# A change to a kernel

A Trainium2 kernel in Tile. Each change is traced through the code before it is run; then its result is given, and at the end why.

## The reference

~~~python
import numpy as np
def setup_inputs():
    B, S, N, D = (16, 4096, 2048, 512)
    return {'x': np.random.randn(B, S, D).astype(np.float32), 'indices': np.sort(np.stack([np.random.choice(S, N, replace=False) for _ in range(B)]), axis=1).astype(np.int64), 'w': np.random.randn(D, D).astype(np.float32)}
def reference(x, indices, w):
    B, S, D = x.shape
    N = indices.shape[1]
    b_idx = np.arange(B)[:, None]
    gathered = x[b_idx, indices, :].copy()
    cs = np.cumsum(gathered, axis=1)
    return np.matmul(cs, w).astype(np.float32)
import numpy as _np_drawn
_drawn = setup_inputs
def setup_inputs():
    _np_drawn.random.seed(137565180)
    return _drawn()
~~~

## The kernel

This version passes the check below.

~~~python
from contextlib import ExitStack
import concourse.bass as bass
import concourse.tile as tile
from concourse import bass_utils, mybir
from concourse.masks import make_identity
from concourse._compat import with_exitstack
P = 128
FP32 = mybir.dt.float32
FP16 = mybir.dt.float16
U32 = mybir.dt.uint32
@with_exitstack
def kernel_body(
    ctx: ExitStack,
    tc: tile.TileContext,
    x: bass.AP,
    indices: bass.AP,
    w: bass.AP,
    out: bass.AP,
):
    nc = tc.nc
    B, S, D = x.shape
    N = indices.shape[1]
    R = 2
    Q = P // R
    DC = D // P
    NT = N // P
    T = B * NT
    FIRST = 2
    AHEAD = 44
    assert D == 512 and N % (R * P) == 0 and T % P == 0
    x_flat = x.rearrange("b s d -> (b s) d")
    const = ctx.enter_context(tc.tile_pool(name="const", bufs=1))
    gp = ctx.enter_context(tc.tile_pool(name="gp", bufs=AHEAD + 4))
    csp = ctx.enter_context(tc.tile_pool(name="csp", bufs=5))
    outp = ctx.enter_context(tc.tile_pool(name="outp", bufs=10))
    psA = ctx.enter_context(tc.tile_pool(name="psA", bufs=3, space=bass.MemoryType.PSUM))
    psB = ctx.enter_context(tc.tile_pool(name="psB", bufs=5, space=bass.MemoryType.PSUM))
    ctx.enter_context(tc.manual_schedule())
    idx_first = const.tile([P, FIRST, 2], U32)
    with nc.allow_non_contiguous_dma(reason="a few indices, one per partition"):
        nc.sync.dma_start(
            out=idx_first[:],
            in_=indices[0, 0 : FIRST * P].bitcast(U32).rearrange("(t p w) -> p t w", p=P, w=2),
        )
    KI = T // P
    idx_rows = indices.bitcast(U32).rearrange("b (t q) -> (b t) q", q=2 * P)
    idx64 = const.tile([P, KI, 2 * P], U32)
    for k in range(KI):
        nc.sync.dma_start(out=idx64[:, k, :], in_=idx_rows[k * P : (k + 1) * P, :])
    w32 = const.tile([P, DC, D], FP32)
    nc.sync.dma_start(out=w32[:], in_=w.rearrange("(c p) d -> p c d", p=P))
    ut = const.tile([P, R, Q], FP16)
    nc.gpsimd.memset(ut[:], 1.0)
    nc.gpsimd.affine_select(
        out=ut[:],
        in_=ut[:],
        compare_op=mybir.AluOpType.is_ge,
        fill=0.0,
        base=0,
        pattern=[[1, R], [R, Q]],
        channel_multiplier=-1,
    )
    ident = const.tile([P, P], FP32)
    make_identity(nc, ident[:])
    idxf = const.tile([P, KI, P], FP32)
    idxg = const.tile([P, KI, P], U32)
    w16 = const.tile([P, DC, D], FP16)
    g16s, cst, obs = {}, {}, {}
    def gather(t):
        g16s[t] = gp.tile([P, D], FP16, name="g16")
        ap = idx_first[:, t, 0:1] if t < FIRST else idxg[:, t // P, t % P : t % P + 1]
        nc.gpsimd.indirect_dma_start(
            out=g16s[t][:],
            out_offset=None,
            in_=x_flat,
            in_offset=bass.IndirectOffsetOnAxis(ap=ap, axis=0),
            element_offset=(t // NT) * S * D,
        )
    def cumsum_tile(t):
        g, r = divmod(t, R)
        if r == 0:
            cst[g] = csp.tile([P, DC, R, P], FP16, name="csT")
        csT = cst[g]
        g16 = g16s.pop(t)
        pa = psA.tile([P, DC, R, Q], FP32, name="pa")
        for c in range(DC):
            nc.tensor.matmul(
                out=pa[:, c],
                lhsT=g16[:, c * P : (c + 1) * P],
                rhs=ut[:],
                start=(c == 0),
                stop=(c == DC - 1),
            )
        dst = csT[:, :, :, r * Q : (r + 1) * Q]
        if t % NT == 0:
            nc.vector.tensor_copy(out=dst, in_=pa[:])
            return
        if r == 0:
            last = cst[g - 1][:, :, R - 1, P - 1 : P]
        else:
            last = csT[:, :, R - 1, r * Q - 1 : r * Q]
        nc.vector.tensor_tensor(
            out=dst,
            in0=pa[:],
            in1=last.unsqueeze(2).broadcast_to([P, DC, R, Q]),
            op=mybir.AluOpType.add,
        )
    def project_tile(t):
        g, r = divmod(t, R)
        if r == 0:
            obs[g] = outp.tile([P, R, D], FP32, name="ob")
        csT = cst[g]
        pb = psB.tile([P, D], FP32, name="pb")
        for c in range(DC):
            nc.tensor.matmul(
                out=pb[:],
                lhsT=csT[:, c, r, :],
                rhs=w16[:, c, :],
                start=(c == 0),
                stop=(c == DC - 1),
            )
        nc.scalar.copy(out=obs[g][:, r, :], in_=pb[:])
        if r == R - 1:
            b, h = divmod(g, NT // R)
            dst = out[b, h * R * P : (h + 1) * R * P, :].rearrange("(p j) d -> p j d", j=R)
            nc.sync.dma_start(out=dst, in_=obs.pop(g)[:])
    for t in range(FIRST):
        gather(t)
    for k in range(KI):
        nc.vector.tensor_copy(out=idxf[:, k, :], in_=idx64[:, k, 0::2])
        idx_ps = psB.tile([P, P], FP32, name="idx_ps", tag="pb")
        nc.tensor.transpose(out=idx_ps[:], in_=idxf[:, k, :], identity=ident[:])
        nc.vector.tensor_copy(out=idxg[:, k, :], in_=idx_ps[:])
    for t in range(FIRST, AHEAD):
        gather(t)
    nc.scalar.copy(out=w16[:], in_=w32[:])
    LAG = R
    for t in range(T + LAG):
        if t + AHEAD < T:
            gather(t + AHEAD)
        if t < T:
            cumsum_tile(t)
        if t >= LAG:
            project_tile(t - LAG)
_INS = ['x', 'indices', 'w']
_OUTS = [((16, 2048, 512), 'float32')]
def kernel(**inputs):
    import numpy as _np
    import concourse.bacc as _bacc
    import concourse.tile as _tile
    from concourse import mybir as _mybir
    from concourse.bass_utils import run_bass_kernel_spmd as _run
    nc = _bacc.Bacc("TRN2", target_bir_lowering=False, num_devices=1)
    arrays, args = {}, []
    for name in _INS:
        a = _np.ascontiguousarray(inputs[name])
        if a.dtype.kind in "iu":
            a = a.astype(_np.int64)
        arrays[f"in_{name}_dram"] = a
        args.append(nc.dram_tensor(f"in_{name}_dram", a.shape, _mybir.dt.from_np(a.dtype), kind="ExternalInput").ap())
    for i, (shape, dtype) in enumerate(_OUTS):
        dt = _mybir.dt.from_np(_np.dtype(dtype))
        args.append(nc.dram_tensor(f"out_{i}_dram", shape, dt, kind="ExternalOutput").ap())
    with _tile.TileContext(nc) as tc:
        kernel_body(tc, *args)
    r = _run(nc, [arrays], core_ids=[0])
    got = tuple(r.results[0][f"out_{i}_dram"] for i in range(len(_OUTS)))
    return got[0]
~~~

## The check

Each version is built for the chip and then run in the instruction-level simulator with its race detector on. The run must end, and the outputs must be finite and agree with the reference within bounds. A version can fail by a data race, a semaphore race, a deadlock, NaN or inf, wrong values, a read of memory that it has not written, or a refusal by the build. The simulator fills memory that was never written with NaN and refuses most reads of bytes that still belong to an earlier tile. Tile gives a tile its slot at its first write; tiles of one tag take their slots in the order in which the code first writes them, while other ready work may be reordered; a deadlock over slots is found when the kernel is built.

## Change 1, to the kernel above

~~~diff
--- before.py
+++ after.py
@@ -2,12 +2,19 @@
 import concourse.bass as bass
 import concourse.tile as tile
 from concourse import bass_utils, mybir
-from concourse.masks import make_identity
 from concourse._compat import with_exitstack
 P = 128
 FP32 = mybir.dt.float32
 FP16 = mybir.dt.float16
 U32 = mybir.dt.uint32
+class Lane:
+    def __init__(self, eng):
+        self.eng = eng
+        self.seen = {}
+    def need(self, sem, value):
+        if value > 0 and self.seen.get(sem.num, 0) < value:
+            self.eng.wait_ge(sem, value)
+            self.seen[sem.num] = value
 @with_exitstack
 def kernel_body(
     ctx: ExitStack,
@@ -25,32 +32,145 @@
     DC = D // P
     NT = N // P
     T = B * NT
-    FIRST = 2
-    AHEAD = 44
+    G = T // R
+    GB = NT // R
+    KI = T // P
+    FIRST = R
+    NG = 16
+    NA = 4
+    NB = 2
+    NC = 4
+    NO = 8
+    AH = 2
     assert D == 512 and N % (R * P) == 0 and T % P == 0
     x_flat = x.rearrange("b s d -> (b s) d")
     const = ctx.enter_context(tc.tile_pool(name="const", bufs=1))
-    gp = ctx.enter_context(tc.tile_pool(name="gp", bufs=AHEAD + 4))
-    csp = ctx.enter_context(tc.tile_pool(name="csp", bufs=5))
-    outp = ctx.enter_context(tc.tile_pool(name="outp", bufs=10))
-    psA = ctx.enter_context(tc.tile_pool(name="psA", bufs=3, space=bass.MemoryType.PSUM))
-    psB = ctx.enter_context(tc.tile_pool(name="psB", bufs=5, space=bass.MemoryType.PSUM))
-    ctx.enter_context(tc.manual_schedule())
+    ps = ctx.enter_context(tc.tile_pool(name="ps", bufs=1, space=bass.MemoryType.PSUM))
     idx_first = const.tile([P, FIRST, 2], U32)
+    idx64 = const.tile([P, KI, 2 * P], U32)
+    idxf = const.tile([P, KI, P], FP32)
+    idxg = const.tile([P, KI, P], U32)
+    w32 = const.tile([P, DC, D], FP32)
+    w16 = const.tile([P, DC, D], FP16)
+    ut = const.tile([P, R, Q], FP16)
+    ident = const.tile([P, P], FP32)
+    g16 = [const.tile([P, R, D], FP16, name=f"g16_{i}") for i in range(NG // R)]
+    cst = [const.tile([P, DC, R, P], FP16, name=f"cst{i}") for i in range(NC)]
+    ob = [const.tile([P, R, D], FP32, name=f"ob{i}") for i in range(NO)]
+    pa = [ps.tile([P, DC, R, Q], FP32, name=f"pa{i}") for i in range(NA)]
+    pb = [ps.tile([P, R, D], FP32, name=f"pb{i}") for i in range(NB)]
+    ctx.enter_context(tc.tile_critical(no_gpsimd_drain=False))
+    def sem(name):
+        return tc.alloc_semaphore(name)
+    s_first, s_w, s_ut, s_wc, s_if, s_pt, s_prep = (
+        sem(f"s_{n}") for n in ("first", "w", "ut", "wc", "if", "pt", "prep")
+    )
+    s_idx = [sem(f"s_idx{k}") for k in range(KI)]
+    s_g = [sem(f"s_g{i}") for i in range(NG)]
+    s_o = [sem(f"s_o{i}") for i in range(NO)]
+    s_a = sem("s_a")
+    s_d = sem("s_d")
+    s_b = sem("s_b")
+    s_e = sem("s_e")
+    pool, pe, dve, act, sp = (
+        Lane(e) for e in (nc.gpsimd, nc.tensor, nc.vector, nc.scalar, nc.sync)
+    )
+    def gather(t):
+        g, r = divmod(t, R)
+        pool.need(s_a, R * (g + 1) - NG)
+        if t < FIRST:
+            pool.need(s_first, 16)
+            ap = idx_first[:, t, 0:1]
+        else:
+            pool.need(s_prep, t // P + 1)
+            ap = idxg[:, t // P, t % P : t % P + 1]
+        nc.gpsimd.indirect_dma_start(
+            out=g16[g % (NG // R)][:, r, :],
+            out_offset=None,
+            in_=x_flat,
+            in_offset=bass.IndirectOffsetOnAxis(ap=ap, axis=0),
+            element_offset=(t // NT) * S * D,
+        ).then_inc(s_g[t % NG], 16)
+    def sums(t):
+        g, r = divmod(t, R)
+        pe.need(s_g[t % NG], 16 * (t // NG + 1))
+        pe.need(s_ut, 4)
+        pe.need(s_d, t - NA + 1)
+        for c in range(DC):
+            mm = nc.tensor.matmul(
+                out=pa[t % NA][:, c],
+                lhsT=g16[g % (NG // R)][:, r, c * P : (c + 1) * P],
+                rhs=ut[:],
+                start=(c == 0),
+                stop=(c == DC - 1),
+            )
+        mm.then_inc(s_a, 1)
+    def carry(t):
+        g, r = divmod(t, R)
+        dve.need(s_b, R * (g - NC + 1))
+        dve.need(s_a, t + 1)
+        dst = cst[g % NC][:, :, :, r * Q : (r + 1) * Q]
+        if t % NT == 0:
+            nc.vector.tensor_copy(out=dst, in_=pa[t % NA][:]).then_inc(s_d, 1)
+            return
+        e = (r - 1) % R
+        last = cst[(t - 1) // R % NC][:, :, R - 1, e * Q + Q - 1 : e * Q + Q]
+        dve.need(s_d, t)
+        nc.vector.tensor_tensor(
+            out=dst,
+            in0=pa[t % NA][:],
+            in1=last.unsqueeze(2).broadcast_to([P, DC, R, Q]),
+            op=mybir.AluOpType.add,
+        ).then_inc(s_d, 1)
+    def project(g, j):
+        pe.need(s_wc, 1)
+        pe.need(s_d, R * (g + 1))
+        pe.need(s_e, g - NB + 1)
+        for c in range(DC):
+            mm = nc.tensor.matmul(
+                out=pb[g % NB][:, j],
+                lhsT=cst[g % NC][:, c, j, :],
+                rhs=w16[:, c, :],
+                start=(c == 0),
+                stop=(c == DC - 1),
+            )
+        mm.then_inc(s_b, 1)
+    def drain(g):
+        act.need(s_o[g % NO], 16 * (g // NO))
+        act.need(s_b, R * (g + 1))
+        nc.scalar.copy(out=ob[g % NO][:], in_=pb[g % NB][:]).then_inc(s_e, 1)
+    def store(g):
+        b, h = divmod(g, GB)
+        dst = out[b, h * R * P : (h + 1) * R * P, :].rearrange("(p j) d -> p j d", j=R)
+        sp.need(s_e, g + 1)
+        nc.sync.dma_start(out=dst, in_=ob[g % NO][:]).then_inc(s_o[g % NO], 16)
     with nc.allow_non_contiguous_dma(reason="a few indices, one per partition"):
         nc.sync.dma_start(
             out=idx_first[:],
             in_=indices[0, 0 : FIRST * P].bitcast(U32).rearrange("(t p w) -> p t w", p=P, w=2),
-        )
-    KI = T // P
+        ).then_inc(s_first, 16)
     idx_rows = indices.bitcast(U32).rearrange("b (t q) -> (b t) q", q=2 * P)
-    idx64 = const.tile([P, KI, 2 * P], U32)
-    for k in range(KI):
-        nc.sync.dma_start(out=idx64[:, k, :], in_=idx_rows[k * P : (k + 1) * P, :])
-    w32 = const.tile([P, DC, D], FP32)
-    nc.sync.dma_start(out=w32[:], in_=w.rearrange("(c p) d -> p c d", p=P))
-    ut = const.tile([P, R, Q], FP16)
-    nc.gpsimd.memset(ut[:], 1.0)
+    for k in range(KI):
+        nc.sync.dma_start(
+            out=idx64[:, k, :], in_=idx_rows[k * P : (k + 1) * P, :]
+        ).then_inc(s_idx[k], 16)
+    nc.sync.dma_start(out=w32[:], in_=w.rearrange("(c p) d -> p c d", p=P)).then_inc(s_w, 16)
+    for g in range(G):
+        store(g)
+    for g in range(G - NO, G):
+        sp.need(s_o[g % NO], 16 * (g // NO + 1))
+    nc.gpsimd.memset(ident[:], 1.0).then_inc(s_ut, 1)
+    nc.gpsimd.memset(ut[:], 1.0).then_inc(s_ut, 1)
+    pool.need(s_ut, 2)
+    nc.gpsimd.affine_select(
+        out=ident[:],
+        in_=ident[:],
+        compare_op=mybir.AluOpType.is_equal,
+        fill=0.0,
+        base=0,
+        pattern=[[-1, P]],
+        channel_multiplier=1,
+    ).then_inc(s_ut, 1)
     nc.gpsimd.affine_select(
         out=ut[:],
         in_=ut[:],
@@ -59,89 +179,36 @@
         base=0,
         pattern=[[1, R], [R, Q]],
         channel_multiplier=-1,
-    )
-    ident = const.tile([P, P], FP32)
-    make_identity(nc, ident[:])
-    idxf = const.tile([P, KI, P], FP32)
-    idxg = const.tile([P, KI, P], U32)
-    w16 = const.tile([P, DC, D], FP16)
-    g16s, cst, obs = {}, {}, {}
-    def gather(t):
-        g16s[t] = gp.tile([P, D], FP16, name="g16")
-        ap = idx_first[:, t, 0:1] if t < FIRST else idxg[:, t // P, t % P : t % P + 1]
-        nc.gpsimd.indirect_dma_start(
-            out=g16s[t][:],
-            out_offset=None,
-            in_=x_flat,
-            in_offset=bass.IndirectOffsetOnAxis(ap=ap, axis=0),
-            element_offset=(t // NT) * S * D,
-        )
-    def cumsum_tile(t):
-        g, r = divmod(t, R)
-        if r == 0:
-            cst[g] = csp.tile([P, DC, R, P], FP16, name="csT")
-        csT = cst[g]
-        g16 = g16s.pop(t)
-        pa = psA.tile([P, DC, R, Q], FP32, name="pa")
-        for c in range(DC):
-            nc.tensor.matmul(
-                out=pa[:, c],
-                lhsT=g16[:, c * P : (c + 1) * P],
-                rhs=ut[:],
-                start=(c == 0),
-                stop=(c == DC - 1),
-            )
-        dst = csT[:, :, :, r * Q : (r + 1) * Q]
-        if t % NT == 0:
-            nc.vector.tensor_copy(out=dst, in_=pa[:])
-            return
-        if r == 0:
-            last = cst[g - 1][:, :, R - 1, P - 1 : P]
-        else:
-            last = csT[:, :, R - 1, r * Q - 1 : r * Q]
-        nc.vector.tensor_tensor(
-            out=dst,
-            in0=pa[:],
-            in1=last.unsqueeze(2).broadcast_to([P, DC, R, Q]),
-            op=mybir.AluOpType.add,
-        )
-    def project_tile(t):
-        g, r = divmod(t, R)
-        if r == 0:
-            obs[g] = outp.tile([P, R, D], FP32, name="ob")
-        csT = cst[g]
-        pb = psB.tile([P, D], FP32, name="pb")
-        for c in range(DC):
-            nc.tensor.matmul(
-                out=pb[:],
-                lhsT=csT[:, c, r, :],
-                rhs=w16[:, c, :],
-                start=(c == 0),
-                stop=(c == DC - 1),
-            )
-        nc.scalar.copy(out=obs[g][:, r, :], in_=pb[:])
-        if r == R - 1:
-            b, h = divmod(g, NT // R)
-            dst = out[b, h * R * P : (h + 1) * R * P, :].rearrange("(p j) d -> p j d", j=R)
-            nc.sync.dma_start(out=dst, in_=obs.pop(g)[:])
-    for t in range(FIRST):
+    ).then_inc(s_ut, 1)
+    for t in range(T):
         gather(t)
     for k in range(KI):
-        nc.vector.tensor_copy(out=idxf[:, k, :], in_=idx64[:, k, 0::2])
-        idx_ps = psB.tile([P, P], FP32, name="idx_ps", tag="pb")
-        nc.tensor.transpose(out=idx_ps[:], in_=idxf[:, k, :], identity=ident[:])
-        nc.vector.tensor_copy(out=idxg[:, k, :], in_=idx_ps[:])
-    for t in range(FIRST, AHEAD):
-        gather(t)
-    nc.scalar.copy(out=w16[:], in_=w32[:])
-    LAG = R
-    for t in range(T + LAG):
-        if t + AHEAD < T:
-            gather(t + AHEAD)
-        if t < T:
-            cumsum_tile(t)
-        if t >= LAG:
-            project_tile(t - LAG)
+        dve.need(s_idx[k], 16)
+        nc.vector.tensor_copy(out=idxf[:, k, :], in_=idx64[:, k, 0::2]).then_inc(s_if, 1)
+    for k in range(KI):
+        pe.need(s_ut, 3)
+        pe.need(s_if, k + 1)
+        nc.tensor.transpose(
+            out=pb[k % NB][:, 0, :P], in_=idxf[:, k, :], identity=ident[:]
+        ).then_inc(s_pt, 1)
+    for k in range(KI):
+        dve.need(s_pt, k + 1)
+        nc.vector.tensor_copy(out=idxg[:, k, :], in_=pb[k % NB][:, 0, :P]).then_inc(s_prep, 1)
+    for t in range(T):
+        carry(t)
+    for t in range(R * AH):
+        sums(t)
+    pe.need(s_prep, KI)
+    for g in range(G):
+        for j in range(R):
+            t = R * (g + AH) + j
+            if t < T:
+                sums(t)
+            project(g, j)
+    act.need(s_w, 16)
+    nc.scalar.copy(out=w16[:], in_=w32[:]).then_inc(s_wc, 1)
+    for g in range(G):
+        drain(g)
 _INS = ['x', 'indices', 'w']
 _OUTS = [((16, 2048, 512), 'float32')]
 def kernel(**inputs):
~~~

### Trace

1. The diff, hunk by hunk.
 - Imports and `Lane`: `make_identity` goes; a per-engine wait helper that skips already observed values arrives.
 - Constants and pools: `gp`, `csp`, `outp`, `psA`, `psB` give way to named single tiles: 8 `g16`, 4 `cst`, 8 `ob`, 4 `pa`, 2 `pb`. `manual_schedule` becomes `tile_critical`.
 - Semaphores: 7 + 2 + 16 + 8 + 4 = 37.
 - Functions `gather`, `sums`, `carry`, `project`, `drain`, `store`, with hand waits.
 - Loads and stores on SP; hand-made `ident`; then the engines' streams, one block after another.

2. Space. `pa` is 4·2·64·4 = 2048 bytes, one bank; four make 4 banks. `pb` is 2·512·4 = 4096 bytes, two banks; two make 4. The total is 8 of 8. Each `pb[:, j]` output is 2048 bytes, one bank, as one matmul requires. SBUF per partition: g16 16 KiB, cst 8, ob 32, w32 8, w16 4, the index tiles a few KiB. It fits far below the limit.

3. `Lane.need`: it skips a wait only when `self.seen` already has an equal or larger value for that semaphore on the same engine. No semaphore is cleared in the printed lines, so a skipped wait is already satisfied. Closed.

4. Pool prologue. Two memsets add 1 each to `s_ut`, `pool.need(s_ut, 2)` covers both, so the cross-core hazard that the Trainium skill describes for consecutive GPSIMD instructions has its semaphore wait. The `ident` select brings 3, the `ut` select 4. Could PE's `pe.need(s_ut, 3)` be met by the `ut` select first? Each core takes its share of the later select only after its share of the earlier one, and completion needs all eight, so 3 means `ident`. `sums` waits for 4. The mask: `p - i == 0` keeps 1.0, else 0.0: the identity. `ut` keeps its pattern `j + 2q - p >= 0`.

5. Indices. `idxf` copy k waits `s_idx[k]` 16, each with its own semaphore, so no partial DMA counts mix. The transpose waits `s_if` k+1 and writes `pb[k]` bank 0. The `idxg` copy waits `s_pt` k+1. Copy 0 may read `pb[0]` while transpose 1 writes `pb[1]`: separate banks. Later `project(0, 0)` reuses `pb[0]`; `pe.need(s_prep, KI)` stands before the loop, so both copies have finished. The gathers wait `t // P + 1`: 1 for t=2..127, 2 for 128..255. Tiles 0 and 1 use `idx_first` after `s_first` 16.

6. Gather slots. t=16: g=8, slot 0, need `2·9 - 16 = 2`: sums(0) and sums(1) are complete. t=255: need 240, covering sums(239), the former user of that half. The write cannot overtake the PE read. On `s_g[0]`, tile 16's increment is issued only after PE passed its wait for tile 0 (sums(0) precedes s_a=2), so at most one DMA is in flight per semaphore. The last target is 16·16 = 256.

7. `sums(t)` on `pa[t % 4]`. t=4 waits `s_d >= 1`, carry(0); t=255 waits 252, carry(251). So DVE has left the bank before PE rewrites it. `start` only at c=0 clears the bank's bits; c=1..3 write disjoint columns whose bits are clear and overwrite, an idiom the Trainium skill's PSUM page allows. `s_a` hangs on the last matmul, and matmuls complete in program order.

8. `carry(t)`. t=1: e=0, column 63 of `cst[0]`, j=1: position 2·63+1 = 127, the end of tile 0. t=2: e=1, `cst[0]` column 127: the end of tile 1. Both are preceded by `dve.need(s_d, t)`, which supplies the same-engine read-after-write wait that the Trainium skill says DRAIN does not. t=16 starts a new batch and copies without a carry. Slot reuse: t=8, g=4 waits `s_b >= 2`, both projections of group 0. The old DVE read of `cst[0]` was carry(2), complete since carry(7) waited `s_d >= 7`. Only one tensor input is in PSUM. Closed.

9. `project`/`drain`/`store`. project(g) waits `s_d >= 2(g+1)` and `s_wc`; for g=2 it waits `s_e >= 1`, drain(0). drain(g) waits `s_b >= 2(g+1)`, so both banks of `pb` are finished and PE's next projection uses the other `pb`. drain(8) waits `s_o[0] >= 16`: store(0) has landed. store(8) is issued after `s_e >= 9`, hence after ACT's wait on `s_o[0]`, so increments do not mix. The tail waits 256 on all eight. `drain` reads two banks in one ScalarE instruction, which the Trainium skill allows on trn2.

10. Is there a cycle? PE: two transposes, sums(0..3), `s_prep`, then sums(2g+4), project(g,0), sums(2g+5), project(g,1). sums(2g+4) needs carry(2g), which needs `s_b >= 2(g-3)`, group g-4, already issued earlier. project(g,0) needs carry(2g+1), whose sum came two groups before. sums(2g+5) needs `s_d >= 2g+2`, the same carry. Gather t needs `s_a` at most t-14 and sums(t) comes afterwards. drain needs a store eight groups back. For g=126 and 127 `t < T` fails, and 4 + 252 = 256 sums were issued. Every wait points backwards.

11. Does the code order, where stores and gathers are printed before their producers, break anything? On SP, `store(0)` is written before any write of `ob[0]`; at run time `s_e >= 1` orders it. The streams are separate queues inside one `tile_critical`, where synchronization is custom. Whether the builder accepts reads traced before the first write in the section is not decided by a printed line; this stays a residual risk rather than a finding.

12. Values. The gathered rows, fp16 cast, mask, column layout `r·64+q`, weights and store pattern `(p j)` match the earlier version; `pb[:, j]` goes to `ob[:, j]` in one copy instead of two.

13. Weighing. No race, shared semaphore or cycle was found. The riskiest new access is the reuse of `cst[g % 4]` by DVE while PE may still project from it, closed by `dve.need(s_b, R * (g - NC + 1))`. The residual doubt is step 11. The forecast is a pass.

Verdict before the run: it passes the check (chance of passing: 85 in 100).

### Result

The version passed the check. It also gave the right result on a Trainium2 chip.

## Why change 1 passed

A near version failed with a data race:

~~~text
RaceCondition: Single-core race (core 0)
READ(ident_68) without proper synchronization with prior op WRITE(ident_68) which is Pool instruction #5, but this READ is only synchronized with Pool instructions through #4.
Prior Instruction I-365 :  PL Memset out=[dt.float32@ident_68_set:[[128, 128], [1, 128]]] mode=Const constant=1065353216 
Current Instruction I-366 :  PL TensorScalarAffineSelect out=[dt.float32@ident_68_set:[[128, 128], [1, 128]]] in=[R[Pool_zero], dt.float32@ident_68_set:[[128, 128], [1, 128]]] base=0 pattern=[[-1, 128]] channel_multiplier=1 compare_op=AluOpType.is_equal fill_value=nan  update:S[s_ut]++1
~~~

From that version to this one:

~~~diff
--- before.py
+++ after.py
@@ -95,5 +95,5 @@
         g, r = divmod(t, R)
         pe.need(s_g[t % NG], 16 * (t // NG + 1))
-        pe.need(s_ut, 2)
+        pe.need(s_ut, 4)
         pe.need(s_d, t - NA + 1)
         for c in range(DC):
@@ -160,5 +160,7 @@
     for g in range(G - NO, G):
         sp.need(s_o[g % NO], 16 * (g // NO + 1))
-    nc.gpsimd.memset(ident[:], 1.0)
+    nc.gpsimd.memset(ident[:], 1.0).then_inc(s_ut, 1)
+    nc.gpsimd.memset(ut[:], 1.0).then_inc(s_ut, 1)
+    pool.need(s_ut, 2)
     nc.gpsimd.affine_select(
         out=ident[:],
@@ -170,5 +172,4 @@
         channel_multiplier=1,
     ).then_inc(s_ut, 1)
-    nc.gpsimd.memset(ut[:], 1.0)
     nc.gpsimd.affine_select(
         out=ut[:],
@@ -186,5 +187,5 @@
         nc.vector.tensor_copy(out=idxf[:, k, :], in_=idx64[:, k, 0::2]).then_inc(s_if, 1)
     for k in range(KI):
-        pe.need(s_ut, 1)
+        pe.need(s_ut, 3)
         pe.need(s_if, k + 1)
         nc.tensor.transpose(
~~~

The place most easily broken is the Pool prologue. Inside `tc.tile_critical(...)` synchronization is custom; in the earlier kernel Tile generated the semaphores for memset, select and `make_identity`.

The near version had `nc.gpsimd.memset(ident[:], 1.0)` without an increment, directly before the select that reads `ident`. Its message names that pair: I-365 Memset writes `ident_68`, I-366 reads it, "only synchronized with Pool instructions through #4", while the write is #5. The deciding rule comes from the message: queue position on Pool does not order a read after the previous Pool write.

Here both memsets carry `.then_inc(s_ut, 1)`, and `pool.need(s_ut, 2)` stands before both selects. The near version's `ut` memset and select lacked a wait too; the run stopped earlier, so that pair is not run.

Two more increments shift every count. `pe.need(s_ut, 1)` became 3, the `ident` select, and `pe.need(s_ut, 2)` became 4, the `ut` select. With the old thresholds, the memsets alone could satisfy both waits (not run). The near message does not show harm on a chip; this version was right on one.

The trace in hindsight. Step 4 names a hazard that does not fit: each memset and its select cover the same 128 partitions from partition 0, so no core reads what a different core wrote, and the wait answers the unsynchronized read that the message reports. Step 4 decided the case: it counts two memset increments, the Pool wait for 2, then 3 for `ident` and 4 for `ut`, which is what the near version lacked. Step 13 ranked the `cst` reuse as riskiest; its wait does hold, since carry(8) needs `s_b` at 2, both projections of group 0. The recounts agree: 37 semaphores, 8 PSUM banks, gather 255 at 240, 4 + 252 = 256 sums, final stores at 256. Step 11 left builder acceptance of the printed stream order open; the pass settles it for this program.

To carry over. When Pool setup moves from Tile's generated semaphores into a hand-synchronized critical section, check that a wait or an explicit drain on Pool covers each memset before the next Pool reader, and recount every later threshold on a semaphore that gains increments.
